# A change to a kernel

A Trainium2 kernel in raw Bass. Each change is traced through the code before it is run; then its result is given, and at the end why.

## The inputs

From the reference program:

~~~python
D_MODEL = 1024
BATCH = 1
SEQ = 256
DEPTH = 1
D_MIX = D_MODEL
D_POOL = D_MIX // 2
POOL_WINDOWS = (2, 4, 8, 16)
N_POOL_GROUPS = len(POOL_WINDOWS)
POOL_GROUP = D_POOL // N_POOL_GROUPS
D_ATTN = D_MIX - D_POOL
HEAD_DIM = 64
N_HEADS = D_ATTN // HEAD_DIM
DILATED_PATTERNS = ((128, 1), (512, 4), (2048, 16))
Q_BLOCK = 128
N_EXPERTS = 32
TOP_K = 4
D_EXPERT = D_MODEL
SWIGLU_LIMIT = 7.0
SWIGLU_ALPHA = 1.702
EPS = 1e-5
NEG_INF = -1e30
kernel_name = 'hybrid_pool_dilated_attn_moe'
_drawn_inputs = setup_inputs
def setup_inputs(seed: int = 0) -> dict:
    key = jax.random.key(seed)
    ks = jax.random.split(key, 14)
    f32 = jnp.float32
    d_in = D_POOL + 3 * D_ATTN
    nrm = lambda k, shape, scale: jax.random.normal(k, shape, f32) * scale
    return {
        'x': nrm(ks[0], (BATCH, SEQ, D_MODEL), 1.0),
        'g_mix': 1.0 + nrm(ks[1], (DEPTH, D_MODEL), 0.02),
        'w_in': nrm(ks[2], (DEPTH, D_MODEL, d_in), D_MODEL ** -0.5),
        'w_pool': nrm(ks[3], (DEPTH, N_POOL_GROUPS, POOL_GROUP, POOL_GROUP), POOL_GROUP ** -0.5),
        'pool_scale': 1.0 + nrm(ks[4], (DEPTH, D_POOL), 0.02),
        'w_out': nrm(ks[5], (DEPTH, D_MIX, D_MODEL), D_MIX ** -0.5),
        'g_ffn': 1.0 + nrm(ks[6], (DEPTH, D_MODEL), 0.02),
        'w_router': nrm(ks[7], (DEPTH, D_MODEL, N_EXPERTS), D_MODEL ** -0.5),
        'b_router': nrm(ks[8], (DEPTH, N_EXPERTS), 0.01),
        'w_gu': nrm(ks[9], (DEPTH, N_EXPERTS, D_MODEL, 2 * D_EXPERT), D_MODEL ** -0.5),
        'b_gu': nrm(ks[10], (DEPTH, N_EXPERTS, 2 * D_EXPERT), 0.01),
        'w_down': nrm(ks[11], (DEPTH, N_EXPERTS, D_EXPERT, D_MODEL), D_EXPERT ** -0.5),
        'b_down': nrm(ks[12], (DEPTH, N_EXPERTS, D_MODEL), 0.01),
        'g_final': 1.0 + nrm(ks[13], (D_MODEL,), 0.02),
    }
def setup_inputs(seed=0):
    import zlib
    import numpy as np
    out = dict(_drawn_inputs(seed))
    spreads = {}
    factors = {'b_gu': 8.0, 'b_down': 8.0, 'g_final': 2.745}
    for name, (base, spread) in spreads.items():
        noise = np.random.default_rng([zlib.crc32(name.encode()), seed]).standard_normal(out[name].shape)
        drawn = base * np.exp(spread * noise) if base else spread * noise
        out[name] = __import__('jax').numpy.asarray(drawn.astype(out[name].dtype))
    for name, factor in factors.items():
        out[name] = (out[name] * factor).astype(out[name].dtype)
    return out
~~~

## The kernel

This version passes the check below. Parts that the changes do not touch are left out, as marked.

~~~python
from contextlib import ExitStack
import concourse.bass as bass
import numpy as np
from concourse import mybir
F32 = mybir.dt.float32
F32R = mybir.dt.float32r
I32 = mybir.dt.int32
U32 = mybir.dt.uint32
ALU = mybir.AluOpType
ACT = mybir.ActivationFunctionType
AX = mybir.AxisListType
P = 128
T, D = 256, 1024
TT = T // P
DC = D // P
DP = 512
DA = 512
H, HD = 8, 64
# ... lines 19 to 23 left out
SLOTS = 64
PAD = 16
N_IN = DP + 3 * DA
UW = 2048
RAW = 9
HALF = N_IN // 2
GU_U, DN_U = 4, 2
EARLY = RAW - GU_U
ITER_U = 2 * (GU_U + DN_U)
PRE_U = GU_U
PAIRS = E // 2
ROUND_TRIPLES = (6, 5, 5, 0)
MORE = sum(ROUND_TRIPLES)
# ... lines 37 to 53 left out
    put("triples", np.tile(ROUND_TRIPLES, (P, 1)))
# ... lines 55 to 62 left out
def hybrid_layer(nc, x, g_mix, w_in, w_pool, pool_scale, w_out, g_ffn, w_router, b_router,
                 w_gu, b_gu, w_down, b_down, g_final, consts, out):
    KB = 1024
    with ExitStack() as ctx:
# ... lines 67 to 78 left out
        raw = at("raw", [P, RAW, 2, UW], F32, 0)
        early = at("early", [P, 2, UW], F32, 144 * KB)
        acc = at("acc", [P, TT, D], F32, 160 * KB)
# ... lines 82 to 88 left out
        dispT = at("dispT", [P, 2, TT, P], F32, 158 * KB)
        bdown = at("bdown", [P, 512], F32, 182 * KB)
        combT = at("combT", [P, TT, P], F32, 195 * KB + 256)
        ysc = at("ysc", [P, 2, 512], F32, 176 * KB)
# ... lines 93 to 97 left out
        gfin = at("gfin", [P, D], F32, 48 * KB)
        outs = at("outs", [P, TT, D], F32, 52 * KB)
        junk3 = [at(f"junk3{t}", [P, D], F32, (184 + 4 * t) * KB) for t in range(TT)]
# ... lines 101 to 134 left out
        def small(name, shape, dt=F32):
# ... lines 136 to 146 left out
        ssq = small("ssq", [P, TT])
        inv = small("inv", [P, TT])
        rs = small("rs", [P, TT])
# ... lines 150 to 167 left out
        ssqh = small("ssqh", [P, 2])
# ... lines 169 to 176 left out
        ps = ctx.enter_context(nc.psum_tensor("ps", [P, 8, 512], F32))
        GU = (0, 2)
        Y = (4, 5)
        M = (6, 7)
        ATT = (6, 7, 4, 5)
        def c_(name, rows=P):
            lo, hi = _AT[name]
            return cst[0:rows, lo:hi]
# ... lines 185 to 188 left out
        half_unit, halves_loaded = sem("half_unit"), [sem(f"halves_loaded{r}") for r in range(2)]
        early_loaded = sem("early_loaded")
        gu_loaded = [[sem(f"gu_loaded{h}{u}") for u in range(2)] for h in range(2)]
        second_loaded, third_loaded, fourth_loaded, last_loaded = (
            [sem(f"second_loaded{k}") for k in range(GU_U)], [sem(f"third_loaded{k}") for k in range(GU_U)],
            [sem(f"fourth_loaded{k}") for k in range(GU_U)],
            [sem(f"last_loaded{k}") for k in range(GU_U)])
        down_loaded = [[sem(f"down_loaded{h}{u}") for u in range(DN_U)] for h in range(2)]
        piece_loaded = [sem(f"piece_loaded{v}") for v in range(2)]
# ... lines 198 to 205 left out
        gT_loaded, gfin_loaded = sem("gT_loaded"), sem("gfin_loaded")
        out_weighted, out_ready = sem("out_weighted"), [sem(f"out_ready{n}") for n in range(TT + 1)]
        stored = sem("stored")
        squares, inv_ready, rstd_ready, scaled = sem("squares"), sem("inv_ready"), sem("rstd_ready"), sem("scaled")
# ... lines 210 to 232 left out
        unit_used = sem("unit_used")
        biasT_ready, bias_added = sem("biasT_ready"), sem("bias_added")
        gu_copied, outputs_ready = sem("gu_copied"), sem("outputs_ready")
# ... lines 236 to 240 left out
        scattered, added, pair_taken = sem("scattered"), sem("added"), sem("pair_taken")
# ... lines 242 to 251 left out
        def buffer(j, third, k):
            return (PRE_U + k if j is None else ITER_U + PRE_U + third * ITER_U + k) % RAW
        def number(j, third):
            return 0 if j is None else j * 3 + (third + 1)
        block = ctx.enter_context(nc.Block())
        @block.sync
        def _(sp):
            sp.dma_start(cst[:, 0:P], consts[:, 0:P]).then_inc(ident_loaded, 16)
            def load_x(b):
                cols = slice(b * 2 * P, (b + 1) * 2 * P)
                sp.dma_start(acc[:, :, cols], x[0, :, cols].rearrange("(t p) n -> p t n", p=P)).then_inc(x_loaded[b], 16)
# ... lines 263 to 285 left out
            def load_gu(e, u, s, half):
                dst = raw[:, s:s + 2].rearrange("p b r n -> p (b r n)")
                src = w_gu[0, bass.ds(e, 1), 4 * u * P:4 * (u + 1) * P, :].rearrange("a (p r) n -> p (a r n)", r=4)
                sp.dma_start(dst, src).then_inc(gu_loaded[half][u], 16)
            def load_gu_piece(e, k, s, loaded):
                src = w_gu[0, bass.ds(e, 1), 4 * (k // 2) * P:4 * (k // 2 + 1) * P, :].rearrange("a (p r) n -> p (a r) n", r=4)
                sp.dma_start(raw[:, s], src[:, 2 * (k % 2):2 * (k % 2) + 2, :]).then_inc(loaded[k], 16)
            def load_halves(e, s):
                src = w_gu[0, bass.ds(e, 1), 0:4 * P, :].rearrange("a (p r) n -> p (a r) n", r=4)
                sp.wait_ge(half_unit, 1)
                sp.dma_start(raw[:, s, 0, :], src[:, 0, :]).then_inc(halves_loaded[0], 16)
                sp.wait_ge(unit_used, 1)
                sp.dma_start(raw[:, s, 1, :], src[:, 1, :]).then_inc(halves_loaded[1], 16)
            def load_down(e, u, s, loaded):
# ... lines 300 to 310 stand in the diff
            sp.wait_ge(half_used, 1)
            load_gu(0, 0, 1, 0)
            sp.wait_ge(win_used, 1)
            first_rows = w_gu[0, 0:1, 4 * P:8 * P, :].rearrange("a (p r) n -> p (a r) n", r=4)
            sp.dma_start(raw[:, 3], first_rows[:, 0:2, :]).then_inc(gu_loaded[0][1], 16)
            load_down(0, 1, 0, down_loaded[0])
            sp.wait_ge(attended, 4)
            load_gu_piece(1, 1, 5, second_loaded)
            sp.wait_ge(ypool_done, 1)
            load_gu_piece(1, 0, 4, second_loaded)
            sp.wait_ge(half_projected, 1)
            sp.dma_start(early[:], first_rows[:, 2:4, :]).then_inc(early_loaded, 16)
            load_gu_piece(1, 3, 7, second_loaded)
            sp.wait_ge(projected, 3)
            load_gu_piece(1, 2, 6, second_loaded)
            load_down(0, 0, 8, down_loaded[0])
            sp.wait_ge(logits, 2)
            sp.dma_start(bgu[:], b_gu[0]).then_inc(bgu_loaded, 16)
            sp.wait_ge(rounds_ready, 1)
            triples = sp.snap(sp.value_load(further[0:1, 0:1], min_val=0, max_val=MORE) + 4)
# ... lines 331 to 337 stand in the diff
                def at_(k):
                    return buffer(j, third, k)
                def gate_up(e, first, half, loaded):
                    if loaded is not None:
                        if j is None and half == 0:
                            load_halves(e, at_(first))
                        for k in range(j is None and half == 0, GU_U):
                            free(i, first + k)
                            load_gu_piece(e, k, at_(first + k), loaded)
                    else:
                        for u in range(2):
                            free(i, first + 2 * u + 1)
                            load_gu(e, u, at_(first + 2 * u), half)
                def down(e, u, k, loaded):
# ... lines 352 to 373 stand in the diff
                sp.dma_start(bdown[h * SLOTS:h * SLOTS + E, :], b_down[0, :, h * 512:(h + 1) * 512]).then_inc(bdown_loaded, 16)
            for third in range(3):
                iteration(0, third)
            with sp.Fori(1, triples) as j:
# ... lines 378 to 388 stand in the diff
                sp.dma_start(out[0, P:T, h * 512:(h + 1) * 512], outs[:, 1, h * 512:(h + 1) * 512]).then_inc(stored, 16)
            sp.wait_ge(stored, 16 * (TT + 1))
        @block.gpsimd
        def _(pool):
            steps = [0]
            def link(ins):
                steps[0] += 1
                ins.then_inc(pool_step, 1)
                pool.wait_ge(pool_step, steps[0])
# ... lines 398 to 402 left out
            link(pool.tensor_tensor(wsA[:, :, 1:W], uT[:, :, 1:W], uT[:, :, 0:W - 1], ALU.add))
            link(pool.tensor_tensor(wsB[:, 0:3, 3:W], wsA[:, 1:4, 3:W], wsA[:, 1:4, 1:W - 2], ALU.add))
            link(pool.tensor_tensor(wsA[:, 2:4, 7:W], wsB[:, 1:3, 7:W], wsB[:, 1:3, 3:W - 4], ALU.add))
            pool.tensor_tensor(wsB[:, 2:3, 15:W], wsA[:, 3:4, 15:W], wsA[:, 3:4, 7:W - 8], ALU.add).then_inc(windows_summed, 1)
            pool.wait_ge(windows_summed, 1)
            for g, w in enumerate(WINDOWS):
                ins = pool.tensor_tensor(pooled[:, g, 0:PAD], window_sums(g)[:, PAD:2 * PAD],
                                         c_("invcount")[:, g * PAD:(g + 1) * PAD], ALU.mult)
            link(ins)
# ... lines 412 to 419 left out
        def _(act):
# ... lines 421 to 424 left out
            act.activation(scrap[:, 0:1], c_("ident")[:, 0:1], ACT.Sqrt)
            def win_part(h, c):
                act.wait_ge(win_loaded[h][c], 16)
                act.activation(winh[h][c][:, :], win[h][c][:, :], ACT.Copy).then_inc(win_high[h], 1)
            def turned_high(b):
                act.wait_ge(x_turned, b + 1)
                for c in (2 * b, 2 * b + 1):
                    ins = act.activation(hTh[:, c, :], ps[:, b, (c % 2) * T:(c % 2 + 1) * T], ACT.Copy,
                                         scale=vecT[:, c:c + 1])
# ... lines 434 to 437 left out
            act.activation(winh[0][0][:, 0:DA], win[0][0][:, 0:DA], ACT.Copy).then_inc(win_high[0], 1)
            act.wait_ge(win_loaded[0][0], 16)
            act.activation(winh[0][0][:, DA:HALF], win[0][0][:, DA:HALF], ACT.Copy).then_inc(win_high[0], 1)
# ... lines 441 to 450 left out
            for t in range(TT):
                act.activation(junk[t][:], acc[:, t, :], ACT.Square, accum_out=ssq[:, t:t + 1]).then_inc(squares, 1)
            win_part(0, 6)
            act.wait_ge(inv_ready, 1)
            act.activation(rs[:], inv[:], ACT.Sqrt).then_inc(rstd_ready, 1)
# ... lines 456 to 460 left out
            act.activation(qT[:].rearrange("p c t -> p (c t)"), ps[:, 6:8, :].rearrange("p a b -> p (a b)"),
                           ACT.Copy).then_inc(q_ready, 1)
            for c in range(6, DC):
                win_part(1, c)
            def wout_part(c):
                if c % 2 == 0:
                    act.wait_ge(wout_loaded[c // 2], 16)
                act.activation(wouth[:, c, :], wout[:, c, :], ACT.Copy).then_inc(wout_high, 1)
# ... lines 469 to 471 left out
            def exps(tile, sm):
                act.wait_ge(max_ready, tile + 1)
                for s in range(H):
                    ins = act.activation(sm[:, s, :], sm[:, s, :], ACT.Exp, bias=nmx[:, tile, s:s + 1],
                                         accum_out=den[:, tile, s:s + 1])
# ... lines 477 to 479 left out
            def copy_probs(n):
                act.wait_ge(probs_turned, n + 1)
                act.activation(prT_of(n), turned_probs(n), ACT.Copy).then_inc(prT_act, 1)
# ... lines 483 to 487 left out
            act.activation(vau[:, 1], ps[:, 3, :].rearrange("p (h d) -> p h d", h=H), ACT.Copy,
                           scale=rs[:, 1:2]).then_inc(v_ready, 1)
            copy_probs(4)
            for j in range(4):
                act.wait_ge(attended, j + 1)
                act.activation(mixh[1][:, j, :], ps[:, ATT[j], 0:T],
                               ACT.Copy).then_inc(ymix_ready, 1)
            act.wait_ge(ypool_done, 1)
            for g in range(4):
                ins = act.activation(mixh[0][:, g, :], ps[:, 4 + g // 2, (g % 2) * T:(g % 2 + 1) * T], ACT.Copy,
                                     scale=vecT[:, DC + g:DC + g + 1])
# ... lines 499 to 501 left out
            def root(t):
                act.wait_ge(inv_ready, t + 2)
                act.activation(rs[:, t:t + 1], inv[:, t:t + 1], ACT.Sqrt).then_inc(rstd_ready, 1)
                act.wait_ge(rstd_ready, t + 2)
                act.activation(h2[:, t, :].rearrange("p (u r q) -> p u q r", u=2, r=4),
                               acc[:, t, :].rearrange("p (u q r) -> p u q r", u=2, r=4), ACT.Copy,
                               scale=rs[:, t:t + 1]).then_inc(scaled, 1)
            def copy_turned(count, t, c, n, bank):
                act.wait_ge(h2_turned, count)
                act.activation(h2T[:, c:c + n, t * P:(t + 1) * P], ps[:, bank, 0:n * P].rearrange("p (c t) -> p c t", c=n),
                               ACT.Copy).then_inc(h2T_act, 1)
            act.wait_ge(added, 1)
            act.activation(junk2[0][:], acc[:, 0, :], ACT.Square, accum_out=ssq[:, 0:1]).then_inc(squares, 1)
# ... lines 515 to 517 left out
            act.activation(junk2[1][:, 0:512], acc[:, 1, 0:512], ACT.Square, accum_out=ssqh[:, 0:1]).then_inc(squares, 1)
            copy_turned(3, 1, 0, 4, 6)
            act.wait_ge(added, 2)
            act.activation(junk2[1][:, 512:D], acc[:, 1, 512:D], ACT.Square, accum_out=ssqh[:, 1:2]).then_inc(squares, 1)
            copy_turned(4, 1, 4, 2, 7)
            root(1)
            act.activation(scrap[:, 3:4], c_("ones")[:, 0:1], ACT.Exp)
            act.wait_ge(top_ready, 1)
            for t in range(TT):
                act.activation(e4[:, t, :], v8[:, t, 0:K], ACT.Exp, bias=nv1[:, t:t + 1],
                               accum_out=s4[:, t:t + 1]).then_inc(exp4_done, 1)
            act.activation(scrap[:, 4:5], c_("ident")[:, 0:1], ACT.Sigmoid)
            def gu_copy(e, half, used):
                act.wait_ge(unit_used, used)
                if not (isinstance(e, int) and e == 0):
                    act.wait_ge(gu_turned, e)
                act.activation(gu[:].rearrange("p (r q) -> p r q", r=8),
                               ps[:, GU[half]:GU[half] + 2, :].rearrange("p a b -> p (a b)").rearrange(
                                   "p (q r) -> p r q", r=8), ACT.Copy).then_inc(gu_copied, 1)
            def sigmoid(e):
                act.wait_ge(gate_clipped, e + 1)
                act.activation(sig[:], gate[:], ACT.Sigmoid, scale=ALPHA).then_inc(sig_done, 1)
            def y_copy(i, half, used):
                act.wait_ge(unit_used, used)
                if not isinstance(i, int):
                    act.wait_ge(scattered, i * 4)
                act.activation(ysc[:, half, :], ps[:, Y[half], :], ACT.Copy).then_inc(outputs_ready, 1)
# ... lines 545 to 547 left out
            last_pair = act.snap(act.value_load(further[0:1, 0:1], min_val=0, max_val=MORE) * 3 + (PAIRS - 1))
            sigmoid(0)
            def used(i, k):
                return i * ITER_U + (PRE_U + k)
            def iteration(i, last):
                gu_copy(i * 2 + 1, 1, used(i, GU_U))
                sigmoid(i * 2 + 1)
                y_copy(i, 0, used(i, 6))
                if not last:
                    gu_copy(i * 2 + 2, 0, used(i, 10))
                    sigmoid(i * 2 + 2)
                    y_copy(i, 1, used(i, 12))
# ... lines 560 to 579 stand in the diff
            def link(ins):
                steps[0] += 1
                ins.then_inc(dve_step, 1)
                dve.wait_ge(dve_step, steps[0])
            dve.wait_ge(vec_turned, 1)
            dve.tensor_copy(vecT[:], ps[:, 7, 0:2 * DC + 4]).then_inc(vec_ready, 1)
            dve.wait_ge(vec_ready, 1)
            def win_rest(h, c):
                dve.wait_ge(win_high[h], c + 2 - h)
                dve.tensor_tensor(winl[h][c][:, :], win[h][c][:, :], winh[h][c][:, :].bitcast(F32),
                                  ALU.subtract).then_inc(win_low[h], 1)
            def turned_low(b):
                dve.wait_ge(hTh_ready, b + 1)
                for c in (2 * b, 2 * b + 1):
                    ins = dve.scalar_tensor_tensor(
                        out=hTl[:, c, :], in0=ps[:, b, (c % 2) * T:(c % 2 + 1) * T], scalar=vecT[:, c:c + 1],
                        in1=hTh[:, c, :].bitcast(F32), op0=ALU.mult, op1=ALU.subtract)
                ins.then_inc(hTl_ready, 1)
            turned_low(0)
            for n, cols in enumerate((slice(0, DA), slice(DA, HALF))):
                dve.wait_ge(win_high[0], n + 1)
                dve.tensor_tensor(winl[0][0][:, cols], win[0][0][:, cols], winh[0][0][:, cols].bitcast(F32),
# ... lines 602 to 610 left out
            dve.wait_ge(squares, 2)
            link(dve.tensor_scalar(inv[:], ssq[:], 1.0 / D, EPS, ALU.mult, ALU.add))
# ... lines 613 to 615 left out
            dve.wait_ge(rstd_ready, 1)
            dve.tensor_scalar(rsq[:], rs[:], HD ** -0.5, None, ALU.mult)
            for t in range(TT):
                ins = dve.tensor_scalar(diag[:, t, :], c_("ident"), rs[:, t:t + 1], None, ALU.mult)
# ... lines 620 to 637 left out
            def mask_and_max(n, sm, bank, lncount, keys):
                dve.wait_ge(scores, n + 1)
                dve.scalar_tensor_tensor(
                    out=sm[:], in0=ps[:, bank:bank + H * keys // 512, :].rearrange("p a (b k) -> p (a b) k", k=keys),
                    scalar=rsq[:, 1 - n:2 - n], in1=bc(c_(lncount).rearrange("p (a k) -> p a k", a=1), P, H, keys),
                    op0=ALU.mult, op1=ALU.add).then_inc(masked, 1)
                dve.wait_ge(masked, n + 1)
                link(dve.tensor_reduce(mxs[:, n, :], sm[:], AX.X, ALU.max))
                dve.tensor_scalar(nmx[:, n, :], mxs[:, n, :], -1.0, None, ALU.mult).then_inc(max_ready, 1)
            dve.wait_ge(const_loaded, 16)
            def normalise(tile, sm, keys):
                dve.wait_ge(exp_done, tile + 1)
                link(dve.reciprocal(rden[:, tile, :], den[:, tile, :]))
                dve.tensor_tensor(sm[:], sm[:], bc(rden[:, tile, :].rearrange("p (h a) -> p h a", a=1), P, H, keys),
                                  ALU.mult).then_inc(normalised, 1)
# ... lines 653 to 669 left out
            dve.tensor_scalar(vau[:, 0], ps[:, 2, :].rearrange("p (h d) -> p h d", h=H), rs[:, 0:1], None,
                              ALU.mult).then_inc(v_ready, 1)
# ... lines 672 to 690 left out
            def add_mixer(t, lo, hi, count):
                dve.wait_ge(projected, count)
# ... lines 693 to 695 left out
            def copy_turned(count, t, c, n, bank):
                dve.wait_ge(h2_turned, count)
                dve.tensor_copy(h2T[:, c:c + n, t * P:(t + 1) * P],
                                ps[:, bank, 0:n * P].rearrange("p (c t) -> p c t", c=n)).then_inc(h2T_dve, 1)
            def inverse_tile(t, count):
                dve.wait_ge(squares, count + 1)
                link(dve.tensor_scalar(inv[:, t:t + 1], ssq[:, t:t + 1], 1.0 / D, EPS, ALU.mult, ALU.add))
                dve.reciprocal(inv[:, t:t + 1], inv[:, t:t + 1]).then_inc(inv_ready, 1)
            def top(t):
                dve.wait_ge(logits, t + 1)
                dve.wait_ge(rstd_ready, t + 2)
# ... lines 707 to 712 left out
                dve.tensor_reduce(mask[:, t, :], onehot[:, t].rearrange("p k e -> p e k"), AX.X,
                                  ALU.add).then_inc(mask_ready, 1)
# ... lines 715 to 722 left out
            def gather_copy(job, count):
                dve.wait_ge(gathered, count)
                dve.tensor_tensor(xT[:, 4 * job:4 * job + 4].rearrange("p c e s -> p c (e s)"),
                                  ps[:, M[job], :].rearrange("p (c s) -> p c s", c=4),
                                  bc(gT[:, 4 * job:4 * job + 4].rearrange("p (c a) -> p c a", a=1), P, 4, P),
                                  ALU.mult).then_inc(xT_ready, 1)
# ... lines 729 to 733 left out
            add_mixer(0, 0, 2, 1).then_inc(added, 1)
# ... lines 735 to 739 left out
            for q in range(2):
                cols = slice(512 + q * 256, 768 + q * 256)
                dve.tensor_tensor(acc[:, 1, cols], ps[:, 3, q * 256:(q + 1) * 256], acc[:, 1, cols], ALU.add).then_inc(
# ... lines 743 to 745 left out
            dve.wait_ge(squares, 5)
# ... lines 747 to 749 left out
            dve.tensor_scalar(nv1[:], v8[:, :, 0], -1.0, None, ALU.mult).then_inc(top_ready, 1)
# ... lines 751 to 773 left out
            def build_gated(count):
                dve.wait_ge(pair_copied, count)
# ... lines 776 to 788 left out
            def next_round(e, count):
                dve.wait_ge(disp_ready, count)
                dve.wait_ge(pair_copied, count)
                dve.tensor_scalar(rank[:, :, bass.ds(e, 2)], rank[:, :, bass.ds(e, 2)], -float(SLOTS), None,
                                  ALU.add).then_inc(pair_taken, 1)
            dve.wait_ge(bgu_loaded, 16)
            for g in range(4):
                src = bgu[:].rearrange("e (h g q r) -> e g r h q", h=2, g=4, r=8)
# ... lines 797 to 803 left out
            last_pair = dve.snap(dve.value_load(further[0:1, 0:1], min_val=0, max_val=MORE) * 3 + (PAIRS - 1))
            dve.wait_ge(comb_turned, 1)
            dve.tensor_copy(combT[:], ps[:, 4, 0:T].rearrange("p (t q) -> p t q", t=TT)).then_inc(combT_ready, 1)
            turned = ps[:, M[0]:M[0] + 2, :].rearrange("p a (m s) -> p (a m) s", s=SLOTS)
            def clip(n, e):
                dve.wait_ge(gu_turned, n + 1)
                dve.tensor_tensor(biased[:].rearrange("p m x s -> p (m x) s"), turned,
                                  bc(biasT[:, :, bass.ds(e, 1)], P, 2 * DC, SLOTS), ALU.add).then_inc(bias_added, 1)
# ... lines 812 to 814 left out
            def swiglu(e, half):
                dve.wait_ge(sig_done, e + 1)
                dve.tensor_tensor(sig[:], gate[:], sig[:], ALU.mult).then_inc(gsig_done, 1)
                dve.wait_ge(gsig_done, e + 1)
                dve.scalar_tensor_tensor(out=actT[:, half], in0=lin[:], scalar=1.0, in1=sig[:], op0=ALU.add,
                                         op1=ALU.mult).then_inc(act_ready, 1)
            def add_scattered(i, job):
                dve.wait_ge(scattered, i * 4 - 4 + (job + 1))
                part = acc[:, job // 2, (job % 2) * 512:(job % 2 + 1) * 512]
                dve.tensor_tensor(part, ps[:, M[job % 2], :], part, ALU.add).then_inc(added, 1)
            dve.wait_ge(biasT_ready, 4)
            clip(0, 0)
            def iteration(i, last):
                swiglu(i * 2, 0)
                if not isinstance(i, int):
                    for job in range(4):
                        add_scattered(i, job)
                dve.wait_ge(disp_turned, i + 1)
                dve.tensor_copy(dispT[:].rearrange("p a t q -> p (a t q)"), ps[:, M[0], :]).then_inc(dispT_ready, 1)
                mine = 0 if isinstance(i, int) else dve.snap(pair_of(i) * 2)
                if not last:
                    dve.wait_ge(pair_taken, i + 1)
                    e = 2 if isinstance(i, int) else dve.snap(pair_of(i + 1) * 2)
                    build_disp(e)
                    pair_ranks(e)
                    build_gated(i + 2)
                    next_round(e, i + 2)
                    gather_copy(0, i * 2 + 3)
                    gather_copy(1, i * 2 + 4)
                clip(i * 2 + 1, mine + 1)
                swiglu(i * 2 + 1, 1)
                if not last:
                    clip(i * 2 + 2, e)
            iteration(0, False)
            with dve.Fori(1, last_pair) as i:
                iteration(i, False)
# ... lines 851 to 872 stand in the diff
        @block.tensor
        def _(pe):
            def mm(out_, lhsT, rhs, start=True, stop=True, shared=False):
                return pe.matmul(out_, lhsT, rhs, start=start, stop=stop, skip_group_check=shared)
            pe.wait_ge(ident_loaded, 16)
            def turn_x(b):
                pe.wait_ge(x_loaded[b], 16)
                for c in (2 * b, 2 * b + 1):
                    for t in range(TT):
                        ins = pe.transpose(ps[:, b, (c % 2) * T + t * P:(c % 2) * T + (t + 1) * P],
                                           acc[:, t, c * P:(c + 1) * P], c_("ident"))
                ins.then_inc(x_turned, 1)
            for _ in range(3):
                mm(ps[:, 4, 0:P], c_("ident"), c_("ident"))
            turn_x(0)
            pe.wait_ge(vec_loaded, 48)
            pe.transpose(ps[:, 7, 0:2 * DC + 4], vecs[:], c_("ident", 2 * DC + 4)[:, 0:2 * DC + 4]).then_inc(vec_turned, 1)
            def by_channel(c, bank, h, column):
                last = c == DC - 1
                for j in range(4):
                    o = ps[:, bank + j // 2, (j % 2) * T:(j % 2 + 1) * T]
                    cols = slice(column + j * P, column + (j + 1) * P)
                    first = c == 0
                    mm(o, winh[h][c][:, cols], hTh[:, c, :], start=first and j % 2 == 0, stop=False, shared=True)
                    mm(o, winh[h][c][:, cols], hTl[:, c, :], start=False, stop=False, shared=True)
                    ins = mm(o, winl[h][c][:, cols], hTh[:, c, :], start=False, stop=last, shared=True)
                return ins
            def first_chunk(parts):
                for product, (w, x_) in enumerate(((winh, hTh), (winh, hTl), (winl, hTh))):
                    if product == 1:
                        pe.wait_ge(hTl_ready, 1)
                    for n, (bank, column) in enumerate(parts):
                        if product != 1:
                            pe.wait_ge((win_low if product else win_high)[0], n + 1)
                        for j in range(4):
                            mm(ps[:, bank + j // 2, (j % 2) * T:(j % 2 + 1) * T],
                               w[0][0][:, column + j * P:column + (j + 1) * P], x_[:, 0, :],
                               start=product == 0 and j % 2 == 0, stop=False, shared=True)
            def by_token(c, h, column):
                first, last = c == 0, c == DC - 1
                for t in range(TT):
                    o, cols, tok = ps[:, 2 + t, :], slice(column, column + DA), slice(t * P, (t + 1) * P)
                    mm(o, hTh[:, c, tok], winh[h][c][:, cols], start=first, stop=False)
                    mm(o, hTh[:, c, tok], winl[h][c][:, cols], start=False, stop=False)
                    ins = mm(o, hTl[:, c, tok], winh[h][c][:, cols], start=False, stop=last)
                return ins
            for _ in range(5):
                mm(ps[:, 5, 0:P], c_("ident"), c_("ident"))
# ... lines 921 to 939 left out
            def score(n, bank, keys):
                tile = 1 - n
                for h in range(H):
                    s = (h % 2) * 4 + h // 2
                    rows = slice((h % 2) * HD, (h % 2 + 1) * HD)
# ... lines 945 to 961 left out
            def project(t, n, chunks):
                tok, cols, o = slice(t * P, (t + 1) * P), slice(n * 512, (n + 1) * 512), ps[:, 2 * t + n, :]
# ... lines 964 to 969 left out
            def turn_probs(n):
                for j in range(4):
                    src = sm0[:, 4 * (n - 4) + j, :] if n >= 4 else sm1[:, 2 * n + j // 2, (j % 2) * P:(j % 2 + 1) * P]
# ... lines 973 to 990 left out
            def attend(j, kb):
                for a in range(2):
                    rows, s = slice(a * HD, (a + 1) * HD), 4 * a + j
# ... lines 994 to 1043 left out
            pe.wait_ge(added, 1)
# ... lines 1045 to 1055 left out
            mm(ps[:, 5, 0:E], c_("earlier"), mask[:, 0, :]).then_inc(ranked, 1)
            pe.wait_ge(h2T_act, 2)
            route(1, range(4))
            for _ in range(3):
                mm(ps[:, 2, 0:P], c_("ident"), c_("ident"))
            pe.wait_ge(half_added, 2)
            turn_chunks(1, (4, 5), 7)
            pe.wait_ge(added, 2)
            turn_chunks(1, (6, 7), 4).then_inc(h2_turned, 1)
            for _ in range(4):
                mm(ps[:, 2, 0:P], c_("ident"), c_("ident"))
# ... lines 1067 to 1069 left out
            mm(ps[:, 3, 0:E], c_("ones"), mask[:, 0, :], stop=False, shared=True)
# ... lines 1071 to 1075 left out
            mm(ps[:, 3, 0:E], c_("earlier"), mask[:, 1, :], start=False, shared=True).then_inc(ranked, 1)
            mm(ps[:, 5, 0:E], c_("ones"), mask[:, 0, :], stop=False)
            mm(ps[:, 5, 0:E], c_("ones"), mask[:, 1, :], start=False).then_inc(ranked, 1)
# ... lines 1079 to 1082 left out
            def gather(job):
                for c in range(4 * job, 4 * job + 4):
                    for t in range(TT):
                        ins = mm(ps[:, M[job], (c % 4) * P:(c % 4 + 1) * P],
# ... lines 1087 to 1089 left out
            def gu_unit(half, c, s, count, pieces=None):
                r = c % 2
                if pieces is third_loaded and c < 2:
                    pe.wait_ge(halves_loaded[r], 16)
                elif pieces is not None:
                    if r == 0:
                        pe.wait_ge(pieces[c // 2], 16)
                elif c % 4 == 0:
                    pe.wait_ge(gu_loaded[half][c // 4], count * 16)
                for b in range(2):
                    for h in range(2):
                        col = h * FE + b * 512
                        weights = early[:, r, col:col + 512] if s is None else raw[:, s, r, col:col + 512]
                        ins = mm(ps[h * SLOTS:(h + 1) * SLOTS, GU[half] + b, :], xT[:, c, half, :],
                                 weights, start=c == 0, stop=c == DC - 1)
# ... lines 1105 to 1122 stand in the diff
                    ins = pe.transpose(ps[:, M[m // 4], (m % 4) * P:(m % 4 + 1) * P],
                                       gu[:, m * P:(m + 1) * P], c_("ident"))
                ins.then_inc(gu_turned, 1)
            def scatter(t, biases):
                for h in range(2):
                    rows = slice(h * SLOTS, (h + 1) * SLOTS)
                    if biases:
                        mm(ps[:, M[h], :], combT[rows, t, :], bdown[rows, :], stop=False)
                    for a in range(2):
                        ins = mm(ps[:, M[h], :], dispT[rows, a, t, :], ysc[rows, a, :],
                                 start=a == 0 and not biases, stop=a == 1)
                    ins.then_inc(scattered, 1)
# ... lines 1135 to 1141 left out
            for c in range(2):
                gu_unit(1, c, buffer(None, 0, 0), 0, second_loaded)
            pe.wait_ge(comb_ready, 1)
            for t in range(TT):
                ins = pe.transpose(ps[:, 4, t * P:(t + 1) * P], comb2[:, t, :], c_("ident"))
# ... lines 1147 to 1150 left out
            triples = pe.snap(pe.value_load(further[0:1, 0:1], min_val=0, max_val=MORE) + 4)
            def iteration(j, third, last, first=False, biases=False, pieces=None):
                i = number(j, third)
                for k in range(DC):
                    if not (first and k < 2):
                        gu_unit(1, k, buffer(j, third, k // 2), i - 1, pieces)
                    if k == (2 if first else 1):
                        pe.wait_ge(gate_clipped, i * 2 + 1)
                        pe.wait_ge(up_clipped, i * 2 + 1)
                    if k == 1 and not first:
                        pe.wait_ge(outputs_ready, i * 2)
                        if biases:
                            pe.wait_ge(bdown_loaded, 32)
                            pe.wait_ge(combT_ready, 1)
                        scatter(0, biases)
# ... lines 1166 to 1171 stand in the diff
                        pe.wait_ge(gated_ready, i + 1)
                        for a in range(2):
                            for t in range(TT):
                                ins = pe.transpose(ps[:, M[0], (2 * a + t) * P:(2 * a + t + 1) * P],
# ... lines 1176 to 1183 stand in the diff
                    if not first:
                        pe.wait_ge(added, i * 4 - 4 + (TT + 4))
                    gather(1)
                    down_unit(0, 1, buffer(j, third, 5), i + 1)
# ... lines 1188 to 1208 stand in the diff
                    pe.wait_ge(up_clipped, i * 2 + 2)
                    turn_gu(i * 2 + 2)
                    down_unit(1, 1, buffer(j, third, 11), i + 1)
# ... lines 1212 to 1218 stand in the diff
            iteration(0, 0, False, pieces=fourth_loaded)
            iteration(0, 1, False)
            iteration(0, 2, False)
            with pe.Fori(1, triples) as j:
                for third in range(3):
                    iteration(j, third, False)
            iteration(triples, 0, False, biases=True)
            iteration(triples, 1, False)
            iteration(triples, 2, True, pieces=last_loaded)
            pe.wait_ge(outputs_ready, triples * 6 + 9)
# ... lines 1229 to 1245 left out
~~~

## The check

Each version is built for the chip and then run in the instruction-level simulator with its race detector on. The run must end, and the outputs must be finite and agree with the reference within bounds. A version can fail by a data race, a semaphore race, a deadlock, NaN or inf, wrong values, a read of memory that it has not written, or a refusal by the build. The simulator fills memory that was never written with NaN and refuses most reads of bytes that still belong to an earlier tile.

## Change 1, to the kernel above

~~~diff
--- before.py
+++ after.py
@@ -300,11 +300,11 @@
                 src = w_down[0, bass.ds(e, 1), :, :].rearrange("a (p r) n -> p (a r) n", r=8)
                 sp.dma_start(raw[:, s].rearrange("p b (r n) -> p (b r) n", r=2),
                              src[:, 4 * u:4 * u + 4, :]).then_inc(loaded[u], 16)
-            def load_pieces(e, u, s):
+            def load_rows(e, r, n, s, loaded):
                 src = w_down[0, bass.ds(e, 1), :, :].rearrange("a (p r) n -> p (a r) n", r=8)
-                for v in range(2):
-                    sp.dma_start(raw[:, s, v, :].rearrange("p (r n) -> p r n", r=2),
-                                 src[:, 4 * u + 2 * v:4 * u + 2 * v + 2, :]).then_inc((halves_loaded, piece_loaded)[u][v], 16)
+                q = r % 4
+                sp.dma_start(raw[:, s].rearrange("p b (r n) -> p (b r) n", r=2)[:, q:q + n, :],
+                             src[:, r:r + n, :]).then_inc(loaded, 16)
             sp.wait_ge(q_summed, 1)
             sp.wait_ge(k_summed, 1)
             sp.dma_start(wpool[:], w_pool[0].rearrange("g c d -> c g d")).then_inc(wpool_loaded, 16)
@@ -331,7 +331,7 @@
             def free(i, k):
                 before = PRE_U + k - RAW
                 sp.wait_ge(unit_used, i * ITER_U + (before if isinstance(i, int) and i == 0 and before < 4 else before + 1))
-            def iteration(j, third, last=False, small=None, small_next=None):
+            def iteration(j, third, last=False, small=None, small_next=None, pieces_next=False):
                 i = number(j, third)
                 a = pair_of(i) * 2
                 nxt = pair_of(i + 1) * 2
@@ -352,22 +352,35 @@
                     free(i, k)
                     load_down(e, u, at_(k), loaded)
                 k = GU_U
-                if j is not None:
+                if last:
+                    free(i, k + 1)
+                    load_rows(a, 4, 2, at_(k + 1), third_loaded[2])
+                    load_rows(a, 6, 2, at_(k + 1), third_loaded[3])
+                elif j is not None:
                     down(a, 1, k + 1, down_loaded[0])
                 k += DN_U
                 if not last:
                     gate_up(nxt, k, 0, small)
                     k += GU_U
                 if last:
-                    for u in range(DN_U):
-                        free(i, k + u)
-                        load_pieces(a + 1, u, at_(k + u))
+                    free(i, k)
+                    load_rows(a + 1, 0, 2, at_(k), halves_loaded[0])
+                    load_rows(a + 1, 2, 2, at_(k), halves_loaded[1])
+                    free(i, k + 1)
+                    load_rows(a + 1, 4, 2, at_(k + 1), piece_loaded[0])
+                    load_rows(a + 1, 6, 1, at_(k + 1), piece_loaded[1])
+                    load_rows(a + 1, 7, 1, at_(k + 1), fourth_loaded[0])
                 else:
                     for u in range(DN_U):
                         down(a + 1, u, k + u, down_loaded[1])
                 if not last:
                     gate_up(nxt + 1, ITER_U, 1, small_next)
-                    down(nxt, 0, ITER_U + GU_U, down_loaded[0])
+                    if pieces_next:
+                        free(i, ITER_U + GU_U)
+                        load_rows(nxt, 0, 2, at_(ITER_U + GU_U), third_loaded[0])
+                        load_rows(nxt, 2, 2, at_(ITER_U + GU_U), third_loaded[1])
+                    else:
+                        down(nxt, 0, ITER_U + GU_U, down_loaded[0])
             iteration(None, 0, small=third_loaded, small_next=fourth_loaded)
             sp.wait_ge(bdown_zeroed, 1)
             for h in range(2):
@@ -378,11 +391,11 @@
                 for third in range(3):
                     iteration(j, third)
             iteration(triples, 0)
-            iteration(triples, 1, small_next=last_loaded)
+            iteration(triples, 1, small_next=last_loaded, pieces_next=True)
             iteration(triples, 2, last=True)
             sp.wait_ge(unit_used, number(triples, 2) * ITER_U + PRE_U)
             sp.dma_start(gfin[:], g_final.rearrange("(a n) -> a n", a=1).broadcast_to([P, D])).then_inc(gfin_loaded, 16)
-            sp.wait_ge(out_ready[0], 2)
+            sp.wait_ge(out_ready[0], 1)
             sp.dma_start(out[0, 0:P, :], outs[:, 0, :]).then_inc(stored, 16)
             for h in range(2):
                 sp.wait_ge(out_ready[1 + h], 1)
@@ -560,20 +573,25 @@
                 else:
                     act.activation(scrap[:, 5:6], c_("ones")[:, 0:1], ACT.Sqrt)
                     act.wait_ge(unit_used, used(i, ITER_U - GU_U))
-                    act.activation(ysc[0:SLOTS, 1, :], ps[0:SLOTS, Y[1], :], ACT.Copy).then_inc(outputs_ready, 1)
+                    act.activation(ysc[:, 1, 0:256], ps[:, Y[1], 0:256], ACT.Copy).then_inc(outputs_ready, 1)
             iteration(0, False)
             with act.Fori(1, last_pair) as i:
                 iteration(i, False)
             iteration(last_pair, True)
-            for t in range(TT):
-                act.wait_ge(added, last_pair * 4 + 2 + TT + 2 * t)
-                act.activation(junk3[t][:], acc[:, t, :], ACT.Square, accum_out=ssq[:, t:t + 1]).then_inc(squares, 1)
+            act.wait_ge(scattered, last_pair * 4 + 2)
+            act.activation(junk3[0][:], ps[:, 0:2, :].rearrange("p a b -> p (a b)"), ACT.Square,
+                           accum_out=ssq[:, 0:1]).then_inc(squares, 1)
+            for h in range(2):
+                cols = slice(h * 512, (h + 1) * 512)
+                act.wait_ge(added, last_pair * 4 + TT + 1 + h)
+                act.activation(junk3[1][:, cols], acc[:, 1, cols], ACT.Square,
+                               accum_out=ssqh[:, h:h + 1]).then_inc(squares, 1)
             for t in range(TT):
                 act.wait_ge(inv_ready, 4 + t)
                 act.activation(rs[:, t:t + 1], inv[:, t:t + 1], ACT.Sqrt).then_inc(rstd_ready, 1)
             act.wait_ge(rstd_ready, 4)
-            act.wait_ge(out_weighted, 1)
-            act.activation(outs[:, 0, 0:512], outs[:, 0, 0:512], ACT.Copy, scale=rs[:, 0:1]).then_inc(out_ready[0], 1)
+            act.wait_ge(out_weighted, 2)
+            act.activation(outs[:, 0, :], outs[:, 0, :], ACT.Copy, scale=rs[:, 0:1]).then_inc(out_ready[0], 1)
         @block.vector
         def _(dve):
             steps = [0]
@@ -851,22 +869,26 @@
             iteration(last_pair, True)
             dve.wait_ge(unit_used, (last_pair + 1) * ITER_U)
             dve.wait_ge(scattered, last_pair * 4)
-            dve.tensor_copy(ysc[SLOTS:P, 1, :], ps[SLOTS:P, Y[1], :]).then_inc(outputs_ready, 1)
-            for job in range(4):
-                dve.wait_ge(scattered, last_pair * 4 + (job + 1))
-                part = acc[:, job // 2, (job % 2) * 512:(job % 2 + 1) * 512]
-                dve.tensor_tensor(part, ps[:, job, :], part, ALU.add).then_inc(added, 1)
+            dve.tensor_copy(ysc[:, 1, 256:512], ps[:, Y[1], 256:512]).then_inc(outputs_ready, 1)
+            def weigh_first(h):
+                cols = slice(h * 512, (h + 1) * 512)
+                dve.tensor_tensor(outs[:, 0, cols], ps[:, h, :], gfin[:, cols], ALU.mult).then_inc(out_weighted, 1)
+            dve.wait_ge(gfin_loaded, 16)
+            dve.wait_ge(scattered, last_pair * 4 + 2)
+            weigh_first(0)
+            for h in range(2):
+                cols = slice(h * 512, (h + 1) * 512)
+                dve.wait_ge(scattered, last_pair * 4 + 3 + h)
+                dve.tensor_tensor(acc[:, 1, cols], ps[:, 2 + h, :], acc[:, 1, cols], ALU.add).then_inc(added, 1)
             def weigh(t, h):
                 cols = slice(h * 512, (h + 1) * 512)
                 return dve.scalar_tensor_tensor(out=outs[:, t, cols], in0=acc[:, t, cols], scalar=rs[:, t:t + 1],
                                                 in1=gfin[:, cols], op0=ALU.mult, op1=ALU.mult)
             inverse_tile(0, 2 * TT + 1)
-            dve.wait_ge(gfin_loaded, 16)
-            dve.wait_ge(added, last_pair * 4 + 4 + TT)
-            dve.tensor_tensor(outs[:, 0, 0:512], acc[:, 0, 0:512], gfin[:, 0:512], ALU.mult).then_inc(out_weighted, 1)
-            inverse_tile(1, 2 * TT + 2)
-            dve.wait_ge(rstd_ready, 4)
-            weigh(0, 1).then_inc(out_ready[0], 1)
+            weigh_first(1)
+            dve.wait_ge(squares, 2 * TT + 4)
+            link(dve.tensor_tensor(ssq[:, 1:2], ssqh[:, 0:1], ssqh[:, 1:2], ALU.add))
+            inverse_tile(1, 2 * TT + 3)
             dve.wait_ge(rstd_ready, 5)
             weigh(1, 0).then_inc(out_ready[1], 1)
             weigh(1, 1).then_inc(out_ready[2], 1)
@@ -1105,18 +1127,17 @@
                 if r == 1:
                     ins.then_inc(unit_used, 1)
                 return ins
-            def down_unit(half, u, s, count, last=False):
-                if not last:
-                    pe.wait_ge(down_loaded[half][u], count * 16)
-                for r in range(4):
-                    if last and r % 2 == 0:
-                        pe.wait_ge(piece_loaded[r // 2] if u else halves_loaded[r // 2], 16 if u else 32)
-                    m = 4 * u + r
+            def down_rows(half, m, n, s):
+                for m in range(m, m + n):
+                    r = m % 4
                     for h in range(2):
                         col = r % 2 * D + h * 512
                         ins = mm(ps[h * SLOTS:(h + 1) * SLOTS, Y[half], :], actT[:, half, m, :],
                                  raw[:, s, r // 2, col:col + 512], start=m == 0, stop=m == DC - 1)
-                ins.then_inc(unit_used, 1)
+                return ins
+            def down_unit(half, u, s, count):
+                pe.wait_ge(down_loaded[half][u], count * 16)
+                down_rows(half, 4 * u, 4, s).then_inc(unit_used, 1)
             def turn_gu(e):
                 pe.wait_ge(gu_copied, e + 1)
                 for m in range(DC):
@@ -1166,6 +1187,10 @@
                     if k == 2 and not first:
                         pe.wait_ge(added, i * 4 - 4 + (TT + 2))
                         scatter(1, biases)
+                    if k == 5 and last:
+                        pe.wait_ge(added, i * 4 - 4 + (TT + 4))
+                        for h in range(2):
+                            mm(ps[:, h, :], c_("ident"), acc[:, 0, h * 512:(h + 1) * 512], stop=False)
                     if k == 3:
                         if not first:
                             pe.wait_ge(added, i * 4 - 4 + (TT + 3))
@@ -1176,8 +1201,8 @@
                                                    gated[:, t, a, :, :].rearrange("p c s -> p (c s)"), c_("ident"))
                         ins.then_inc(disp_turned, 1)
                 pe.wait_ge(act_ready, i * 2 + 1)
-                down_unit(0, 0, buffer(j, third, 4), i + 1)
                 if not last:
+                    down_unit(0, 0, buffer(j, third, 4), i + 1)
                     pe.wait_ge(disp_ready, i + 2)
                     pe.wait_ge(dispT_ready, i + 1)
                     gather(0)
@@ -1188,21 +1213,36 @@
                     pe.wait_ge(xT_ready, i * 2 + 4)
                     turn_gu(i * 2 + 1)
                 else:
+                    pe.wait_ge(third_loaded[0], 16)
+                    down_rows(0, 0, 2, buffer(j, third, 4))
                     pe.wait_ge(dispT_ready, i + 1)
-                    pe.wait_ge(added, i * 4 - 4 + (TT + 4))
                     turn_gu(i * 2 + 1)
-                    down_unit(0, 1, buffer(j, third, 5), i + 1)
-                gap = GU_U if last else 0
+                    pe.wait_ge(third_loaded[1], 32)
+                    down_rows(0, 2, 2, buffer(j, third, 4)).then_inc(unit_used, 1)
+                    pe.wait_ge(third_loaded[2], 32)
+                    down_rows(0, 4, 2, buffer(j, third, 5))
+                    pe.wait_ge(third_loaded[3], 32)
+                    down_rows(0, 6, 2, buffer(j, third, 5)).then_inc(unit_used, 1)
                 if not last:
                     for k in range(DC):
                         gu_unit(0, k, buffer(j, third, 6 + k // 2), i + 1, third_loaded if first else None)
                 pe.wait_ge(act_ready, i * 2 + 2)
                 if last:
-                    down_unit(1, 0, buffer(j, third, 10 - gap), i + 1, last=True)
+                    s = buffer(j, third, 10 - GU_U)
+                    pe.wait_ge(halves_loaded[0], 32)
+                    down_rows(1, 0, 2, s)
                     pe.wait_ge(outputs_ready, i * 2 + 1)
                     last_scatter(0, 0)
-                    down_unit(1, 1, buffer(j, third, 11 - gap), i + 1, last=True)
+                    pe.wait_ge(halves_loaded[1], 32)
+                    down_rows(1, 2, 2, s).then_inc(unit_used, 1)
                     last_scatter(0, 1)
+                    s = buffer(j, third, 11 - GU_U)
+                    pe.wait_ge(piece_loaded[0], 16)
+                    down_rows(1, 4, 2, s)
+                    pe.wait_ge(piece_loaded[1], 16)
+                    down_rows(1, 6, 1, s)
+                    pe.wait_ge(fourth_loaded[0], 32)
+                    down_rows(1, 7, 1, s).then_inc(unit_used, 1)
                 else:
                     down_unit(1, 0, buffer(j, third, 10), i + 1)
                     pe.wait_ge(gate_clipped, i * 2 + 2)
@@ -1212,7 +1252,8 @@
             def last_scatter(a, t):
                 for h in range(2):
                     rows = slice(h * SLOTS, (h + 1) * SLOTS)
-                    ins = mm(ps[:, 2 * t + h, :], dispT[rows, a, t, :], ysc[rows, a, :], start=a == 0, stop=a == 1)
+                    ins = mm(ps[:, 2 * t + h, :], dispT[rows, a, t, :], ysc[rows, a, :],
+                             start=a == 0 and t == 1, stop=a == 1)
                     if a == 1:
                         ins.then_inc(scattered, 1)
             iteration(None, 0, False, first=True, pieces=second_loaded)
~~~

### Trace

1. Hunks in order.
- SP `load_pieces` becomes `load_rows(e, r, n, s, loaded)`: rows r..r+n-1 of `w_down` into one raw slot.
- SP `iteration` gains `pieces_next`. The last pair's down weights arrive in eight parts on `third_loaded[0..3]`, `halves_loaded`, `piece_loaded` and `fourth_loaded[0]`.
- The SP tail waits `out_ready[0]` for 1 instead of 2.
- ACT tail: `ysc[:, 1, 0:256]` comes from bank 5, Square from banks 0 and 1, two half squares go into `ssqh`, and one scaling covers all of `outs[:, 0]`.
- DVE tail: `ysc[:, 1, 256:512]` from bank 5, `weigh_first` from banks 0 and 1, adds only for token tile 1, and a sum of `ssqh`.
- PE: `down_rows`, and a preload of `acc[:, 0]` into banks 0 and 1 at k == 5. The last iteration's down work is split, and `last_scatter` accumulates for t = 0.

2. Slots. Third 2 gives `buffer` = (16 + 24 + k) % 9 = (4 + k) % 9. Gate-up k = 0..3 uses slots 4..7, k = 4 uses 8, k = 5 uses 0, k = 6 uses 1, and k = 7 uses 2. SP loads down rows 0..3 from third 1 with k = ITER_U + GU_U = 16, and (28 + 16) % 9 = 8. The other loads use k+1 = 5, then 6 and 7, which are slots 0, 1 and 2. PE reads `buffer(j, third, 4)`, 5, `10 - GU_U` = 6 and `11 - GU_U` = 7. All agree, and `free` is called before each new slot.

3. Row placement. `q = r % 4` puts rows 4 and 5 at 0 and 1, row 6 at 2, and row 7 at 3. `down_rows` reads `raw[:, s, r // 2, r % 2 * D + h * 512]` with r = m % 4, so row 7 is at b = 1, column 1024. That is position 3 of the view `p (b r) n`. The loop `for m in range(m, m + n)` evaluates its range before m is rebound. Start at m = 0 and stop at m = 7 are kept.

4. Can a load wait be met by the wrong DMA? In the first iteration `gate_up(..., third_loaded)` with half 0 and j None loads k = 1..3, because k = 0 is covered by `load_halves`. So `third_loaded[0]` is 0 before the tail and reaches 16, while 1, 2 and 3 go from 16 to 32. PE waits 16, 32, 32, 32. `halves_loaded` goes 16 to 32, and PE waits 32 twice. `piece_loaded` has no other printed use and is waited at 16. `fourth_loaded[0]` got 16 from the half 1 gate-up and then 32; PE waits 32. The first 16s are consumed by PE long before, and each tail semaphore has a single tail DMA. The partial-count hazard of two DMAs in flight on one semaphore does not arise.

5. `unit_used` in the last iteration: four gate-up units, then increments after rows 2-3 and rows 6-7 of half 0, and after rows 2-3 and row 7 of half 1. The total is i*12 + 4 + 8. ACT waits `used(i, 6)` and `used(i, 8)`, and DVE waits (last_pair+1)*12 = i*12 + 12. These agree.

6. Preload. Are banks 0 and 1 free at k == 5? Their last reader is `gu_copy(i*2, 0)` on ACT. PE passed `gu_copied` ≥ 2i+1 in `turn_gu` at the end of the previous iteration, so the read is over. Is `acc[:, 0]` final? The wait is `added` ≥ 4i - 4 + 6 = 4i + 2, which is the base of 2 plus four jobs per pair through pair i-1. The scatters feeding those adds are issued at k = 1 and k = 2, before k = 5, and DVE's adds need only `sig_done`, so no cycle forms. The removed wait before `turn_gu` had the same count and now stands earlier, so bank 7 is still protected.

7. Written bits. The preload has start True on all 128 partitions of banks 0 and 1. Later `gu_unit(1, ...)` writes banks 2 and 3, `down_rows` banks 4 and 5, and `turn_gu` banks 6 and 7. `last_scatter(0, 0)` has start False and adds, and `last_scatter(a=1)` adds and stops. For t = 1, start is True at a = 0 on banks 2 and 3, already copied out before `turn_gu(i*2+1)`. The operands are fp32 with contraction over 128 partitions, a legal form that earlier ident matmuls share. Banks 0 and 1 thus hold acc plus both experts.

8. `outputs_ready`: y_copy(i, 0) gives 2i+1, and the two halves of bank 5 give 2i+3 = 6*triples + 9 with i = 3*triples + 3. PE waits for that number. The DVE increment needs the final unit, so it cannot satisfy the earlier 2i+1 wait. `ysc[:, 1]` columns 0..255 and 256..511 are both written. Each engine has already waited for `scattered` ≥ 4i, which covers the old readers.

9. Tail counts. `squares` is 5 before the tail. The PSUM Square makes 6, and the halves make 7 and 8. `inverse_tile(0, 5)` waits 6, then DVE waits 8, then `inverse_tile(1, 7)` waits 8. `inv_ready` reaches 4 and 5, and `rstd_ready` 4 and 5. DVE issues both adds before waiting for `squares` 6, and ACT's half squares need `added` 4*last_pair + 3 and + 4, exactly those adds. No deadlock. `out_weighted` reaches 2 before ACT scales the row, and one `out_ready[0]` increment matches the wait for 1.

10. Memory. `gfin` (48 to 52 KB) and `outs` (52 to 60 KB) lie in slot 3, last used by the previous iteration's k = 11: (28 + 11) % 9 = 3. SP waits `unit_used` ≥ i*12 + 4 before the `gfin` DMA, and DVE waits `gfin_loaded` before writing `outs`. `junk3[0]` is now written after `scattered` + 2, which implies `outputs_ready` from DVE, so DVE's earlier work is behind it. The later DVE lines touch `outs`, `acc`, `ssq` and `inv` only. `ssqh` was read by DVE before `inv_ready` 3, which ACT has awaited. The left-out allocations at 184 to 192 KB are not visible.

11. Bank sharing by readers. ACT reads `ps[:, Y[1], 0:256]` and DVE reads `ps[:, Y[1], 256:512]`, both released by the same `unit_used` value. The old split was by partitions 0-63 and 64-127, in separate quadrants. The new one shares every quadrant of bank 5. Also `weigh_first(0)` and ACT's Square both read bank 0 after `scattered` + 2, whereas `weigh_first(1)` follows `squares` 6. The Trainium skill's PSUM page says two engines on the same bank and quadrant collide even read against read, so on silicon this is a real hazard. As a data race in memory terms, two reads change nothing and neither order alters a value. Whether the simulator's check counts read against read is not shown by any printed line.

12. Is there any unordered pair with a writer? PE's `last_scatter(1, 1)` writes banks 2 and 3 while banks 0 and 1 are read. DVE reads 2 and 3 only after `scattered` + 3 and + 4. `acc[:, 1]` is written by DVE and reread by `weigh` after `rstd_ready` 5, which follows ACT's squares of it. None remains.

13. Weighing. The counts, slots, values and write orderings all close. The riskiest new access is the PSUM-resident row in banks 0 and 1, closed by `pe.wait_ge(added, i * 4 - 4 + (TT + 4))` and start False for t = 0. The one open exposure is simultaneous ACT and DVE reading of banks 5 and 0. If the check treats that as a bank conflict, the first failure is at bank 5. The forecast is a pass with that reservation.

Verdict before the run: it passes the check (chance of passing: 66 in 100).

### Result

The version failed with a data race.

~~~text
PsumBankConflict: PSUM bank conflict (core 0): DVE READ(ps) and the earlier Activation READ(ps) both use PSUM bank 5, partitions 0-31, and nothing orders them: the earlier instruction is Activation instruction #182 and engine DVE is only synchronized with Activation instructions through #180.
Prior Instruction I-1080 : ACT Activation wait:S[unit_used]>=R[Activation_tmp_1077] out=[dt.float32@ysc_62_set+512:[[1024, 128], [1, 256]]] in=[dt.float32@ps_set+2560:[[4096, 128], [1, 256]], 0, 1, 0] func=ActivationFunctionType.Copy  update:S[outputs_ready]++1
Current Instruction I-1555 : DVE TensorCopy wait:S[scattered]>=R[DVE_tmp_1510] out=[dt.float32@ysc_62_set+768:[[1024, 128], [1, 256]]] in=[dt.float32@ps_set+2816:[[4096, 128], [1, 256]]]  update:S[outputs_ready]++1
~~~

## Trying a fix

Step 11 names it: Activation #182 reads `ps` bank 5, columns 0-255; the current DVE TensorCopy reads 256-511. DVE is synchronized only through #180. Restoring the partition split separates the quadrants; `weigh_first(0)`, likewise unordered on bank 0, must follow the sixth `squares` increment.

~~~diff
--- before.py
+++ after.py
@@ -574,5 +574,5 @@
                     act.activation(scrap[:, 5:6], c_("ones")[:, 0:1], ACT.Sqrt)
                     act.wait_ge(unit_used, used(i, ITER_U - GU_U))
-                    act.activation(ysc[:, 1, 0:256], ps[:, Y[1], 0:256], ACT.Copy).then_inc(outputs_ready, 1)
+                    act.activation(ysc[0:SLOTS, 1, :], ps[0:SLOTS, Y[1], :], ACT.Copy).then_inc(outputs_ready, 1)
             iteration(0, False)
             with act.Fori(1, last_pair) as i:
@@ -870,5 +870,5 @@
             dve.wait_ge(unit_used, (last_pair + 1) * ITER_U)
             dve.wait_ge(scattered, last_pair * 4)
-            dve.tensor_copy(ysc[:, 1, 256:512], ps[:, Y[1], 256:512]).then_inc(outputs_ready, 1)
+            dve.tensor_copy(ysc[SLOTS:P, 1, :], ps[SLOTS:P, Y[1], :]).then_inc(outputs_ready, 1)
             def weigh_first(h):
                 cols = slice(h * 512, (h + 1) * 512)
@@ -876,5 +876,4 @@
             dve.wait_ge(gfin_loaded, 16)
             dve.wait_ge(scattered, last_pair * 4 + 2)
-            weigh_first(0)
             for h in range(2):
                 cols = slice(h * 512, (h + 1) * 512)
@@ -886,4 +885,5 @@
                                                 in1=gfin[:, cols], op0=ALU.mult, op1=ALU.mult)
             inverse_tile(0, 2 * TT + 1)
+            weigh_first(0)
             weigh_first(1)
             dve.wait_ge(squares, 2 * TT + 4)
~~~

Bank 5 is read on partitions 0-63 by ACT and 64-127 by DVE, as in the passing kernel. Both `weigh_first` reads now follow `squares` 6, posted by the Square that reads banks 0 and 1. The two adds still precede that wait, so ACT's half squares cannot deadlock, and `out_weighted` still reaches 2. What remains is a hidden fault in the preload, or in the earlier write of `junk3[0]` over left-out allocations. Chance of passing: 85 in 100.

The patched version passed the check.

The pass confirms the partition split in bank 5. The move of `weigh_first(0)` shares that pass and was not tested alone; the patched version was not run on a chip. Each part removes its fault: the first puts the bank 5 reads in different quadrants, and the second orders the bank 0 reads. "must follow the sixth `squares` increment" is too strong: ACT's Square waiting for `weigh_first(0)` would order bank 0 as well. The patch gives up the column split and the overlap of `weigh_first(0)` with that Square. The printed code shows no further place to mend.

## Why change 1 failed

The rule that decides the case is in the Trainium skill's PSUM page: two engines must not access one bank and 32-partition quadrant at once, reads against reads included, and disjoint columns do not help. Before the change, `0:SLOTS` and `SLOTS:P` kept these two copies in different quadrants. The page measures `PSUM_COLLISION` and wrong data when ScalarE and VectorE reads overlap.

The trace in hindsight. Step 11 found the exact pair, the shared release and the skill's rule, then set it aside: "Whether the simulator's check counts read against read is not shown by any printed line." Step 13 forecast a pass on that. It weighed the pair as a race in memory values, though the page includes two reads in the rule. Step 12 then narrowed the search to pairs "with a writer", which excluded the real fault.

Step 11 also named a second fault, in bank 0. The failing run stopped at bank 5, so no run reported that pair. The patched version does not have it, because `inverse_tile(0, 2 * TT + 1)` makes DVE wait for `squares` 6 before `weigh_first(0)`. Step 1 miscounts the parts of the last pair's down weights: there are nine `load_rows` calls, four for the first expert and five for the second, not eight. Step 10 says that the later DVE lines touch `outs`, `acc`, `ssq` and `inv` only, but they also read `ps`, `ssqh`, `rs` and `gfin`. Neither slip bears on the failure. The slot, load and semaphore counts of steps 2, 4, 5, 8 and 9 recount correctly.

To carry over. When a change lets two of TensorE, ScalarE and VectorE access PSUM, by a new split or a new read or write, check that the two accesses fall in different banks or different 32-partition quadrants, or that a wait orders them. Disjoint columns and read-only access give no protection.
